# A change to a kernel

A Trainium2 kernel in raw Bass. Each change is traced through the code before it is run; then its result is given, and at the end why.

## The inputs

From the reference program:

~~~python
D_MODEL = 1024
BATCH = 1
SEQ = 256
DEPTH = 1
CHUNK = 64
Q_BLOCK = 128
SB_HEAD_DIM = 64
SB_HEADS = D_MODEL // 128
SB_WIDTH = SB_HEADS * SB_HEAD_DIM
SSM_WIDTH = D_MODEL // 2
SSM_GROUP = 16
SSM_GROUPS = SSM_WIDTH // SSM_GROUP
SSM_STATE = 64
N_MEM = 256
XA_HEADS = 4
XA_HEAD_DIM = D_MODEL // XA_HEADS
D_FF = 11 * D_MODEL // 4
CONV_WIDTH = 3
RMS_EPS = 1e-6
IN_WIDTH = 3 * SB_WIDTH + SSM_WIDTH + 2 * D_MODEL
D_MIX = D_MODEL
D_MLSTM = D_MIX // 2
N_MLSTM_HEADS = 4
DH_MLSTM = D_MLSTM // N_MLSTM_HEADS
CONV_W = 4
D_GMLP = D_MIX - D_MLSTM
N_GMLP_GROUPS = 8
DG_GMLP = D_GMLP // N_GMLP_GROUPS
GMLP_BLOCK = 128
D_IN = 4 * D_MLSTM + 2 * N_MLSTM_HEADS + 2 * D_GMLP
N_EXPERT_GROUPS = 4
EXPERTS_PER_GROUP = 8
N_EXPERTS = N_EXPERT_GROUPS * EXPERTS_PER_GROUP
TOP_K = 2
D_FF_EXPERT = 512
MOE_BLOCK = 128
EPS = 1e-6
_drawn_inputs = setup_inputs
def setup_inputs(seed=0):
    out = dict(first_inputs(seed))
    for name, value in second_inputs(seed + 1).items():
        if name != "x":
            out[name + "_2"] = value
    return out
def setup_inputs(seed=0):
    import zlib
    import numpy as np
    out = dict(_drawn_inputs(seed))
    spreads = {}
    factors = {'b_gate': 7.304,
     'ssm_a_re': 8.0,
     'ssm_b_re': 3.189,
     'ssm_b_im': 3.04,
     'ssm_c_re': 2.862,
     'ssm_c_im': 2.847,
     'ssm_b_glu': 6.614,
     'ffn_conv_b': 4.994,
     'norm1_g_2': 3.528,
     'b_igate_2': 8.0,
     'g_mlstm_out_2': 4.148,
     'g_gmlp_v_2': 8.0,
     'b_spatial_2': 8.0,
     'g_gmlp_out_2': 6.251,
     'norm2_g_2': 4.044,
     'b_router_group_2': 8.0,
     'b_router_expert_2': 4.932,
     'final_g_2': 2.917}
    for name, (base, spread) in spreads.items():
        noise = np.random.default_rng([zlib.crc32(name.encode()), seed]).standard_normal(out[name].shape)
        drawn = base * np.exp(spread * noise) if base else spread * noise
        out[name] = __import__('jax').numpy.asarray(drawn.astype(out[name].dtype))
    for name, factor in factors.items():
        out[name] = (out[name] * factor).astype(out[name].dtype)
    return out
~~~

## The kernel

This version passes the check below. Parts that the changes do not touch are left out, as marked.

~~~python
from contextlib import ExitStack
import numpy as np
import concourse.bass as bass
from concourse import mybir
ALU = mybir.AluOpType
ACT = mybir.ActivationFunctionType
F32 = mybir.dt.float32
I32 = mybir.dt.int32
F32R = mybir.dt.float32r
AX = mybir.AxisListType
P = 128
D = 1024
T = 256
KT = D // P
TT = T // P
# ... lines 16 to 26 left out
NE = 32
EG = 8
NG = 4
CAP = 64
MAXR = T // CAP
PAIRS = NE // 2
FE = 512
# ... lines 34 to 59 left out
for slot, width in (("table", 1), ("table2", 3), ((0, 0), 2), ((0, 1), 3), ((0, 2), 2), ((1, 0), 1), ((1, 1), 2),
                    ((1, 2), 1), ((2, 0), 1), ((2, 1), 2), ((2, 2), 1), ((3, 0), 1), ((3, 1), 2), ((3, 2), 1),
                    ("last", 1)):
    FILLERS[slot] = LEFT[:width]
    LEFT = LEFT[width:]
assert not LEFT
# ... lines 66 to 81 left out
for j in range(2, FT):
    HIGHS[j] = (max(UNIT_AT[unit] + 1 for unit in LOWS[j] if unit is not None), 0)
# ... lines 84 to 90 left out
PER_PAIR = 12
LOADS = PAIRS * PER_PAIR
HELD = 22
PARAMS = 7
# ... lines 95 to 100 stand in the diff
DOWN_AT.update({PAIRS - 2: LOADS - 8, PAIRS - 1: LOADS - 4})
# ... lines 102 to 114 stand in the diff
    def __init__(self, banks, plan, freed, order=None):
        self.banks, self.plan, self.freed, self.order = banks, plan, freed, order
        self.at = {key: n for n, (key, _) in enumerate(plan)}
    def bank(self, key):
        return self.banks[self.at[key] % len(self.banks)]
    def claim(self, pe, key):
        before = self.at[key] - len(self.banks)
        if before >= 0:
            pe.wait_ge(*self.read(self.plan[before][0]))
    def read(self, key):
        reader = self.plan[self.at[key]][1]
        semaphore, start, step = self.freed[reader]
        if self.order is not None:
            return semaphore, start + step * (self.order.index(key) + 1)
        return semaphore, start + step * sum(r == reader for _, r in self.plan[:self.at[key] + 1])
def program(nc, dram, out):
    with ExitStack() as ctx:
        def sb(name, shape, dt=F32):
            return ctx.enter_context(nc.sbuf_tensor(name, shape, dt))
        def sem(name):
            return ctx.enter_context(nc.semaphore(name))
        ident = sb("ident", [P, P])
# ... lines 137 to 142 stand in the diff
        rstd = sb("rstd", [P, 24])
        rt = sb("rt", [P, 24])
        masks_at = nc.sbuf_base + -nc.sbuf_base % 32
        mask_le = sb("mask_le", [P, 3, P])
# ... lines 147 to 149 left out
        before_at = nc.sbuf_base + -nc.sbuf_base % 32
        before = sb("before", [P, P])
# ... lines 152 to 155 left out
        assert nc.sbuf_base >= before_at + 4 * 512
        arena_at = nc.sbuf_base + -nc.sbuf_base % 32
# ... lines 158 to 161 left out
        sq_at = nc.sbuf_base + -nc.sbuf_base % 32
        sq = sb("sq", [P, KT, T])
        ring_at = nc.sbuf_base + -nc.sbuf_base % 32
        ring = sb("ring", [P, RING, UNIT])
        parts_at = nc.sbuf_base + -nc.sbuf_base % 32
        parts = sb("parts", [P, SPLIT_RING * UNIT + KT * T])
        assert parts_at == arena_at + 4 * (30720 + 2 * 2 * UNIT + 3 * KT * T + RING * UNIT)
        tri = spare[:, 1, 0:P]
        mask_far = spare[:, 1, P:4 * P].rearrange("p (b t) -> p b t", t=P)
        def view(start, *shape, parts=P):
            n = int(np.prod(shape))
            v = arena[0:parts, start:start + n]
            if len(shape) == 1:
                return v
            names = "abcd"[:len(shape)]
            sizes = {names[i]: shape[i] for i in range(len(shape))}
            return v.rearrange(f"p ({' '.join(names)}) -> p {' '.join(names)}", **sizes)
        def rounded(name, start, shape, base=None):
            return nc.alloc_sbuf_tensor_at(name, shape, F32R, offset=(base or arena_at) + 4 * start)
# ... lines 181 to 204 left out
        mem = view(28160, KT, T)
# ... lines 206 to 241 left out
        xres_high = rounded("residual_rows_high", 0, [P, TT, D])
        xres_low = rounded("residual_rows_low", 0, [P, TT, D], masks_at)
        assert masks_at + 4 * TT * D <= before_at
# ... lines 245 to 248 left out
        lmask = view(2568, TT, NE)
        lgrp = view(2064, TT, NG, EG)
        sel1, sel2 = view(2632, TT, EG), view(2648, TT, EG)
        first = view(2664, EG)
        selw = view(2672, TT, NE)
# ... lines 254 to 263 stand in the diff
        scrap = view(5120, 4, 512)
# ... lines 265 to 271 stand in the diff
        held = [wide[s // 2][:, (s % 2) * 2 * UNIT:(s % 2 + 1) * 2 * UNIT] for s in range(HELD)]
# ... lines 273 to 278 stand in the diff
        STAT, MSTAT = psum[7], psum[6]
        landed = [sem(f"landed{i}") for i in range(RING)]
        expert_in, last_in = [sem(f"expert_in{i}") for i in range(WIDE_HELD)], sem("last_expert_in")
        expert_used = sem("expert_used")
# ... lines 283 to 333 left out
        tok_sums, xres_ready, final_in = sem("token_sums"), sem("residual_rows_high_in"), sem("final_gain_in")
        w_r_gained = sem("router_weights_gained")
        down_half, y_gained = sem("down_first_half"), sem("result_gained")
        g_ready, gath_done, xg_low, xg_high = sem("gather_ready"), sem("gather_done"), sem("xg_low"), sem("xg_high")
# ... lines 338 to 378 left out
        ybank = [[pb.bank(("out2", 0)), pb.bank(("out2", 2))], [pb.bank(("out2", 1)), STAT]]
        dbank = [psum[6], pb.bank(("out2", 3))]
# ... lines 381 to 394 left out
        xplan += [(("lg", 0), "dve"), (("rank", 0), "dve"), (("count", 0), "dve")]
        xb = BankRing(psum[4:7], xplan, {"act": (x_freed["act"], 0, 1), "dve": (x_freed["dve"], 0, 1),
                                         "op32": (op32, 2 * KT, 2), "decay": (dec_in, 0, 1)})
        def col(name, i=0):
            start = COLS[name][0] + i
            return cols[:, start:start + 1]
        block = ctx.enter_context(nc.Block())
        @block.sync
        def _(sp):
            def load(tile, key, first, end, semaphore):
                sp.dma_start(tile[:, first:end], dram[key][:, first:end]).then_inc(semaphore, 16)
            def unit(n):
                sp.dma_start(ring[:, n], dram["stream"][n]).then_inc(landed[n], 16)
            load(mem, "memT", 0, 1, s_mem[0])
            unit(0)
            load(mem, "memT", 1, 2, s_mem[1])
            load(mem, "memT", 2, 4, s_mem[2])
# ... lines 412 to 414 left out
            load(mem, "memT", 4, 8, s_mem[3])
            for n in range(2, RING):
                unit(n)
            sp.dma_start(bbd[:], dram["ssm_b"]).then_inc(s_par, 16)
            sp.dma_start(craw[:], dram["ssm_c"]).then_inc(s_par, 16)
            stream = dram["stream"]
            with sp.Fori(1, DENSE // RING) as i:
                for s in range(RING):
                    sp.wait_ge(used, RING * i + (s + 1 - RING))
                    sp.dma_start(ring[:, s], stream[bass.ds(RING * i + s, 1)].rearrange("a p n -> p (a n)")
                                 ).then_inc(landed[s], 16)
            experts = dram["experts"]
            def first_load(s):
# ... lines 428 to 433 stand in the diff
            sp.wait_ge(op_low, KT)
            first_load(7)
            sp.wait_ge(used, UNIT_AT["out2", 3] + 1)
            first_load(10)
            first_load(12)
            sp.wait_ge(used, UNIT_AT["out2", 5] + 1)
            first_load(11)
            first_load(13)
            sp.wait_ge(used, UNIT_AT["out2", 7] + 1)
            for s in range(14, 18):
                first_load(s)
            sp.wait_ge(y_rows, 4)
            sp.wait_ge(lg_done, 1)
            first_load(21)
            for n in range(WIDE_HELD, WIDE):
                sp.wait_ge(expert_used, 2 * (n + 1 - WIDE_HELD))
                if n < WIDE - 1:
# ... lines 451 to 471 stand in the diff
                sp.dma_start(out[:, tt, some], result[:, tt, some]).then_inc(s_out, 16)
            sp.wait_ge(s_out, 64)
        @block.gpsimd
        def _(pool):
# ... lines 476 to 481 left out
            pool.affine_select(out=ident[:], in_=ones[:], compare_op=ALU.is_equal, fill=0.0, base=0,
# ... lines 483 to 496 left out
            link(pool.affine_select(out=head_sel[:], in_=head_sel[:], compare_op=ALU.is_equal, fill=0.0, base=0,
# ... lines 498 to 503 left out
            pool.iota(slots[:], pattern=[[1, CAP]], base=0, channel_multiplier=0,
                      allow_small_or_imprecise_dtypes=True).then_inc(consts, 1)
        @block.scalar
        def _(act):
# ... lines 508 to 535 left out
            def gained_inputs(gain, high, n_, sums_done):
                for i in range(4):
                    for k in range(2 * i, 2 * i + 2):
                        act.wait_ge(x_ready, n_ + (k + 1 if i == 0 else 2 * i + 2))
                        act.mul(high[:, k], x[:, k], col(gain, k)).then_inc(xg_high_in, 1)
# ... lines 541 to 543 left out
            def evict(key, unit, dst, scale=None):
# ... lines 545 to 547 left out
                else:
                    act.mul(dst, pb.bank(key)[:], scale).then_inc(p_freed["act"], 1)
# ... lines 550 to 572 left out
            act.dma_start(cols[:], dram["cols"]).then_inc(s_cols, 16)
            act.dma_start(ssm[:, 0:3], dram["ssm_a"]).then_inc(s_ssm, 16)
            def later_params():
                for g in range(2):
                    act.dma_start(bsp[64 * g:64 * g + 64], bass.AP(
                        tensor=dram["bsp"].tensor, offset=g * P, ap=[[0, 64], [2 * P, 4], [1, P]])).then_inc(s_par2, 16)
                act.dma_start(w_if, dram["w_if"]).then_inc(s_par2, 16)
                act.dma_start(b_if, dram["b_if"]).then_inc(s_par2, 16)
                act.dma_start(w_r, dram["w_r"]).then_inc(s_par2, 16)
                act.dma_start(b_r, bass.AP(tensor=dram["b_r"].tensor, offset=0, ap=[[0, P], [1, 36]])
                              ).then_inc(s_par2, 16)
            def first_memory_tile(k):
                act.wait_ge(s_mem[k], 16)
                act.activation(msq[:, k], mem[:, k], ACT.Square).then_inc(mem_squares, 1)
# ... lines 587 to 589 left out
                act.mul(mem[:, k], mem[:, k], col("mem", k)).then_inc(mem_gained, 1)
            def memory_tiles(i):
                act.wait_ge(s_mem[min(i + 1, 3)], 16)
                act.activation(msq[:, 2 * i:2 * i + 2], mem[:, 2 * i:2 * i + 2], ACT.Square).then_inc(mem_squares, 1)
# ... lines 594 to 617 left out
            def evict_first(key, i, dst, scale=None):
# ... lines 619 to 622 left out
                else:
                    act.mul(dst, eb.bank((key, i))[:], scale).then_inc(e_freed, 1)
# ... lines 625 to 627 left out
            act.copy(hb[:, 20:22], rstd[:, 0:TT]).then_inc(mem_scale, 1)
            for tt in range(TT):
                act.mul(xv[:, tt, 0:512], eb.bank(("xv", tt))[:], rstd[:, tt:tt + 1]).then_inc(m_freed, 1)
# ... lines 631 to 720 left out
            for i in range(4):
                act.wait_ge(merged_ready, i + 1)
                act.mul(two(hh, i), two(merged, i), 0.25).then_inc(merged_high, 1)
# ... lines 724 to 726 left out
            for i in range(2):
                act.copy(yh[:, 4 * i:4 * i + 4], mem[:, 4 * i:4 * i + 4]).then_inc(mem_high, 1)
# ... lines 729 to 799 left out
            act.dma_start(mixw, dram["mixw"]).then_inc(s_par2, 16)
# ... lines 801 to 804 left out
            for i in range(TT):
                unit_used(("v2", 3))
                act.mul(v2[:, i], pb.bank(("v2", i))[:], rstd[:, i:i + 1]).then_inc(p_freed["act"], 1)
# ... lines 808 to 897 left out
            def residual_rows(i):
                act.wait_ge(y_rows, i + 1)
                act.mul(xres_high[:, i % 2, (i // 2) * 512:(i // 2) * 512 + 512], ybank[i % 2][i // 2][:],
                        rstd[:, i % 2:i % 2 + 1]).then_inc(xres_ready, 1)
# ... lines 902 to 913 left out
            link(act.mul(rsm[:, :, 0], rsm[:, :, 5], -1.0))
            for tt in range(TT):
                act.activation(rsm[:, tt, 8:12], lg[:, tt, 0:NG], ACT.Exp, bias=rsm[:, tt, 0:1],
                               accum_out=rsm[:, tt, 1:2]).then_inc(rt_exp, 1)
            residual_rows(2)
# ... lines 919 to 928 stand in the diff
                if p or r is not None:
                    act.wait_ge(hx_ready, total(r, PAIRS, p))
                act.activation(hx, psum[4][:], ACT.Silu).then_inc(silu_done, 1)
            def hidden_turned(r, p):
                act.wait_ge(hT_done, total(r, PAIRS, p + 1))
                act.copy(hT.rearrange("p f c -> p (f c)"), psum[4][:]).then_inc(hT_ready, 1)
            def weighed_high(r, p):
                act.wait_ge(scwT_ready, total(r, PAIRS, p + 1))
                act.wait_ge(down_half, total(r, PAIRS, p + 1))
                act.mul(ygh[:, 0:512], dbank[0][:], w_slot).then_inc(yg_high, 1)
# ... lines 939 to 951 stand in the diff
            def last_weighed_high(rounds_done):
                act.wait_ge(scwT_ready, rounds_done * PAIRS)
                act.wait_ge(down_half, rounds_done * PAIRS)
                act.mul(ygh[:, 0:512], dbank[0][:], w_slot).then_inc(yg_high, 1)
                act.wait_ge(expert_used, rounds_done * LOADS)
                act.mul(ygh[:, 512:1024], dbank[1][:], w_slot).then_inc(yg_high, 1)
# ... lines 958 to 965 left out
            for i in range(4):
                act.wait_ge(y_rows, n_rounds * 4 + (i + 1))
                act.activation(scrap[:, i], ybank[i % 2][i // 2][:], ACT.Square, accum_out=tsum[:, i // 2, i % 2:i % 2 + 1]
                               ).then_inc(tok_sums, 1)
            act.wait_ge(scales, 10)
            for tt, c in ((1, 0), (0, 1)):
                some = slice(c * 512, c * 512 + 512)
                act.wait_ge(y_gained, c + 1)
                act.mul(result[:, tt, some], result[:, tt, some], rstd[:, tt:tt + 1]).then_inc(res_scalar, 1)
        @block.vector
        def _(dve):
# ... lines 977 to 983 left out
            def ts(o, a, s1, op0, s2=None, op1=None):
                if op1 is None:
                    return dve.tensor_scalar(o, a, s1, None, op0)
                return dve.tensor_scalar(o, a, s1, s2, op0, op1)
            def tt_(o, a, b, op):
                return dve.tensor_tensor(o, a, b, op)
            def stt(o, a, s1, b, op0, op1):
                return dve.scalar_tensor_tensor(out=o, in0=a, scalar=s1, in1=b, op0=op0, op1=op1)
# ... lines 992 to 1012 left out
            def add_gained(norm, key, gain, high, low, n_):
# ... lines 1014 to 1017 left out
                def scaled_out(i):
                    dve.wait_ge(*pb.read((key, i)))
                    for some in pieces(i):
                        n_ = some.stop - some.start
                        tt_(post[:, some], post[:, some], rms[:, 0:n_], ALU.mult).then_inc(scaled, n_)
                def added(i):
                    for some in pieces(i):
                        done_x[0] += some.stop - some.start
                        dve.wait_ge(scaled, done_x[0])
                        tt_(x[:, some], x[:, some], post[:, some], ALU.add).then_inc(x_ready, some.stop - some.start)
# ... lines 1028 to 1082 left out
            ts(hb[:, 16:20], cols[:, COLS["b_glu"][0]:COLS["b_glu"][0] + 4], 0.5, ALU.mult).then_inc(dve_halves, 1)
# ... lines 1084 to 1110 left out
            ts(cang, t1, -1.0, ALU.mult, np.pi / 2, ALU.add).then_inc(ssm_args, 1)
# ... lines 1112 to 1159 left out
            def output_matrices():
# ... lines 1161 to 1168 left out
                ts(neg, cbd[:, 0], -1.0, ALU.mult).then_inc(ssm_ready, 1)
# ... lines 1170 to 1195 left out
            def y_out(i):
                dve.wait_ge(y_done, 4 * i + 4)
                stt(yT[:, i], uT[:, i], col("d", i), STAT[:, 0:T], ALU.mult, ALU.add).then_inc(y_freed, 1)
# ... lines 1199 to 1205 left out
            def softplus(r):
                dve.wait_ge(sp_ln, r + 1)
                stt(az, zm[r % 2], 0.0, az, ALU.max, ALU.add).then_inc(sp_ready, 1)
# ... lines 1209 to 1245 left out
            def states_out(i):
# ... lines 1247 to 1249 left out
                stt(two(gt, i), two(gt, i), 1.0, two(yT, i), ALU.add, ALU.mult).then_inc(ossm_ready, 1)
# ... lines 1251 to 1257 left out
            def states_gated(i):
# ... lines 1259 to 1264 left out
                stt(two(merged, i), two(merged, i), 2.0, mg[:, i % 2], ALU.mult, ALU.add).then_inc(merged_ready, 1)
# ... lines 1266 to 1291 left out
            def memory_lows():
                for i in range(2):
                    dve.wait_ge(mem_high, i + 1)
                    some = slice(4 * i, 4 * i + 4)
                    tt_(yl[:, some], mem[:, some], yh[:, some].bitcast(F32), ALU.subtract).then_inc(mem_low, 1)
# ... lines 1297 to 1314 left out
            def peaks(i):
# ... lines 1316 to 1323 left out
                ts(sm[:, 0, i:i + 1], sm[:, 2, i:i + 1], xscale[:, 1, i % 2:i % 2 + 1], ALU.mult).then_inc(max_ready, 1)
            def rescaled(i):
                dve.wait_ge(prob_exp, i + 1)
                link(dve.reciprocal(sm[:, 3, i:i + 1], sm[:, 1, i:i + 1]))
                ts(prob[:, i % 2], prob[:, i % 2], sm[:, 3, i:i + 1], ALU.mult).then_inc(prob_ready, 1)
# ... lines 1329 to 1351 left out
            def scaled_up(j):
# ... lines 1353 to 1355 left out
                tt_(up[:, j % 3, :, 4:4 + T], xb.bank(("up", j))[:].rearrange("p (c t) -> p c t", c=2),
                    rb[:].unsqueeze(1).to_broadcast([P, 2, T]), ALU.mult).then_inc(x_freed["dve"], 1)
# ... lines 1358 to 1412 left out
            ts(ifr[:, 1], bank[32:32 + MH, 0:T], b_if[32:32 + MH], ALU.add).then_inc(if_ready, 1)
            ts(ifr[:, 0], bank[0:MH, 0:T], b_if[0:MH], ALU.add).then_inc(x_freed["dve"], 1)
# ... lines 1415 to 1422 left out
            ts(ifr[:, 1], ifr[:, 1], -1.0, ALU.mult, 41.0, ALU.min).then_inc(if_rows, 1)
# ... lines 1424 to 1427 left out
            for i in range(TT):
                ts(gv[:, i], gv[:, i], rstd[:, i:i + 1], ALU.mult).then_inc(vn_ready, 1)
            weights_low("qk2", 0)
            weights_low("qk2", 1)
            def decay_in(i):
# ... lines 1433 to 1436 left out
                ts(d[:, T:384], bank[:, P:T], gT[:, 0, 1, i:i + 1], ALU.subtract, 0.0, ALU.max).then_inc(dec_in, 1)
# ... lines 1438 to 1445 left out
            def gated(i):
# ... lines 1447 to 1452 left out
                stt(hm[:, i], so[:, i], 1.0, bank[:, 0:T], ALU.add, ALU.mult).then_inc(x_freed["dve"], 1)
                dve.wait_ge(*xb.read(("num", i)))
                stt(hden[:, i], hden[:, i], -2.0 * EPS, hden[:, i], ALU.mult, ALU.mult).then_inc(hm_ready, 1)
# ... lines 1456 to 1587 left out
            def pick(values, w, where, best, tmp, found=None):
# ... lines 1589 to 1597 left out
                link(tt_(where, where, over(tmp, w), ALU.is_equal))
# ... lines 1599 to 1601 left out
            in_group = gsel.unsqueeze(3).to_broadcast(spread_groups)
            pick(lg[:, :, 0:NG], NG, gsel, r_[5], r_[6], rt_max)
            link(tt_(lgrp, lg[:, :, NG:NG + NE].rearrange("p a (g e) -> p a g e", g=NG), in_group, ALU.mult))
            link(dve.tensor_reduce(le, lgrp.rearrange("p a g e -> p a e g"), AX.X, ALU.add))
            pick(le, EG, sel1, r_[7], r_[6])
            link(stt(rest, sel1, -3.0e38, le, ALU.mult, ALU.add))
# ... lines 1608 to 1610 left out
            tt_(selm.rearrange("p a (g e) -> p a g e", g=NG), both.unsqueeze(2).to_broadcast(spread_groups), in_group,
                ALU.mult).then_inc(sel_ready, 1)
            def residual_lows(c):
                some = slice(c * 512, c * 512 + 512)
                for tt in range(TT):
                    dve.wait_ge(xres_ready, 2 * c + tt + 1)
                    stt(xres_low[:, tt, some], ybank[tt][c][:], rstd[:, tt:tt + 1], xres_high[:, tt, some].bitcast(F32),
# ... lines 1618 to 1620 left out
            link(ts(r_[13], r_[4], 1.0, ALU.add))
# ... lines 1622 to 1625 left out
            bank = xb.bank(("rank", 0))
            tt_(lmask, bank[:, 0:TT * NE].rearrange("p (a e) -> p a e", a=TT), selm, ALU.mult
                ).then_inc(x_freed["dve"], 1)
            dve.wait_ge(*xb.read(("rank", 0)))
            link(stt(rank[:, :, 0:NE], selm, -1.0, lmask, ALU.add, ALU.add))
# ... lines 1631 to 1643 stand in the diff
                              ).then_inc(x_freed["dve"], 1)
            dve.wait_ge(*xb.read(("count", 0)))
            tt_(wts, sel1, over(r_[14], EG), ALU.mult)
            link(tt_(rest, sel2, over(r_[15], EG), ALU.mult))
            link(tt_(wts, wts, rest, ALU.add))
            link(tt_(wall[:, :, 0:NE].rearrange("p a (g e) -> p a g e", g=NG),
                     wts.unsqueeze(2).to_broadcast(spread_groups), in_group, ALU.mult))
            link(ts(cnt[:, 1:2], cnt[:, 0:1], CAP + 0.5, ALU.is_gt, 1.0, ALU.add))
            for r in range(2, MAXR):
                link(ts(cnt[:, 2:3], cnt[:, 0:1], CAP * r + 0.5, ALU.is_gt))
                link(tt_(cnt[:, 1:2], cnt[:, 1:2], cnt[:, 2:3], ALU.add))
# ... lines 1655 to 1664 stand in the diff
                    dve.wait_ge(scwT_ready, total(r, PAIRS, p))
                for e in range(2):
                    for tt in range(TT):
                        column = bass.ds(total(r, NE, 2 * p + e), 1)
                        ins = ts(scw[:, tt, CAP * e:CAP * e + CAP], slots[:], rank[:, tt, column],
                                 ALU.is_equal, wall[:, tt, column], ALU.mult)
                ins.then_inc(scw_ready, 1)
            def hidden(r, p):
                dve.wait_ge(silu_done, total(r, PAIRS, p + 1))
                tt_(hx, hx, psum[5][:], ALU.mult).then_inc(hx_ready, 1)
            def scatter_turned(r, p):
                dve.wait_ge(scwT_done, total(r, PAIRS, p + 1))
                dve.tensor_reduce(w_slot, psum[5][:, 0:T], AX.X, ALU.add)
                ts(scwT[:], psum[5][:, 0:T], 0.0, ALU.not_equal).then_inc(scwT_ready, 1)
            def weighed_low(r, p):
                for c in range(2):
                    dve.wait_ge(yg_high, total(r, 2 * PAIRS, 1 + 2 * p + c + 1))
                    some = slice(c * 512, c * 512 + 512)
                    stt(ygl[:, some], dbank[c][:], w_slot, ygh[:, some].bitcast(F32), ALU.mult, ALU.subtract
                        ).then_inc(yg_low, 1)
# ... lines 1685 to 1700 stand in the diff
                scatter_turned(r, PAIRS - 1)
            def last_weighed_low(rounds_done):
                for c in range(2):
                    dve.wait_ge(yg_high, rounds_done * (2 * PAIRS) + c)
                    some = slice(c * 512, c * 512 + 512)
                    stt(ygl[:, some], dbank[c][:], w_slot, ygh[:, some].bitcast(F32), ALU.mult, ALU.subtract
                        ).then_inc(yg_low, 1)
            dve.nop().then_inc(yg_high, 1)
            dve.wait_ge(rounds_ready, 1)
            n_rounds = dve.value_load(rounds[0:1, 0:1], min_val=1, max_val=MAXR)
            experts_of_round(None)
            with dve.If(n_rounds > 1):
# ... lines 1713 to 1729 stand in the diff
            def unit(key):
                k = UNIT_AT[key]
                pe.wait_ge(landed[k % RING], 16 * (k // RING + 1))
                return ring[:, k % RING]
            def mm(o, a, b, start, stop):
                return pe.matmul(o, a, b, start=start, stop=stop, skip_group_check=True)
# ... lines 1736 to 1746 left out
            def rows_low(banks, key, src):
                w_low = low_part(key)
                for kk in range(2):
                    k = 2 * (key[1] % 4) + kk
                    for tt in range(TT):
                        ins = mm(banks[tt][:], src[:, k, tt * P:tt * P + P], w_low[:, kk * 512:kk * 512 + 512], False,
                                 k == KT - 1)
                ins.then_inc(used, 1)
            def rows_high(banks, key, src):
                w_high = high_part(key)
                for kk in range(2):
                    k = 2 * (key[1] % 4) + kk
                    for tt in range(TT):
                        for part in src:
                            mm(banks[tt][:], part[:, k, tt * P:tt * P + P], w_high[:, kk * 512:kk * 512 + 512],
# ... lines 1762 to 1840 left out
            def first_memory_unit(u):
                w = unit(("xv", u))
                for kk in range(2):
                    pe.wait_ge(mem_gained, u + 2 if u else kk + 1)
# ... lines 1845 to 2210 left out
            def decay_rows(i):
                xb.claim(pe, ("rows", i))
                mm(xb.bank(("rows", i))[:, 0:T], head_sel[:, i], ifr[:, 0], True, True).then_inc(rows_done, 1)
# ... lines 2214 to 2352 left out
            xb.claim(pe, ("rank", 0))
            sums_at = xb.bank(("rank", 0))
# ... lines 2355 to 2368 left out
            for _ in range(2):
                mm(dbank[1][:, 0:P], ident[:], ones[:], True, True)
            xb.claim(pe, ("rank", 0))
            pe.wait_ge(sel_ready, 1)
            o = xb.bank(("rank", 0))
            mm(o[:, 0:NE], before[:], selm[:, 0], True, True)
            mm(o[:, NE:2 * NE], before[:], selm[:, 1], True, False)
            mm(o[:, NE:2 * NE], ones[:], selm[:, 0], False, True).then_inc(rank_done, 1)
            xb.claim(pe, ("count", 0))
            o = xb.bank(("count", 0))
            mm(o[:, 0:NE], ones[:], selm[:, 0], True, False)
            mm(o[:, 0:NE], ones[:], selm[:, 1], False, True).then_inc(rank_done, 1)
# ... lines 2381 to 2398 stand in the diff
                for tt in range(TT):
                    tile = slice(tt * P, tt * P + P)
                    mm(ybank[tt][c][:], scwT[:, tile], ygh[:, some], False, False)
                    ins = mm(ybank[tt][c][:], scwT[:, tile], ygl[:, some], False, True)
                    if last:
                        ins.then_inc(y_rows, 1)
            def double(r, n):
                s, w = n % HELD, n // 2
                if n % 2 == 0:
                    pe.wait_ge(expert_in[w % WIDE_HELD], total(r, 16 * IN_WIDE[w % WIDE_HELD], 16 * (w // WIDE_HELD + 2)))
                elif n == LOADS - 1:
                    pe.wait_ge(last_in, total(r, 16, 16))
# ... lines 2411 to 2430 stand in the diff
                for f in range(FE // P):
                    ins = pe.transpose(psum[4][:, f * P:f * P + P], hx[:, f * P:f * P + P], ident[:])
                ins.then_inc(hT_done, 1)
            def scatter_turned(r, p):
                pe.wait_ge(scw_ready, total(r, PAIRS, p + 1))
                for tt in range(TT):
                    ins = pe.transpose(psum[5][:, tt * P:tt * P + P], scw[:, tt], ident[:])
                ins.then_inc(scwT_done, 1)
            def downs(r, p):
                pe.wait_ge(hT_ready, total(r, PAIRS, p + 1))
                for f in range(FE // P):
                    if p == PAIRS - 2 and f == 2:
                        hidden_turned(r, PAIRS - 1)
                    w = double(r, DOWN_AT[p] + f)
                    for c in range(2):
                        for e in range(2):
                            a = e * UNIT + c * 512
                            ins = mm(dbank[c][half[e]], hT[:, f, half[e]], w[:, a:a + 512], f == 0, f == FE // P - 1)
                        if f == FE // P - 1 and c == 0:
                            ins.then_inc(down_half, 1)
                    ins.then_inc(expert_used, 1)
# ... lines 2452 to 2472 stand in the diff
                    pe.wait_ge(yg_low, total(r, 2 * PAIRS, 2 * PAIRS - 3 + c))
                    scatter(c)
                scatter_turned(r, PAIRS - 1)
                downs(r, PAIRS - 1)
                for c in range(2):
                    pe.wait_ge(yg_low, total(r, 2 * PAIRS, 2 * PAIRS - 1 + c))
                    scatter(c, True)
# ... lines 2480 to 2494 left out
def lay_out(a):
    win, win2 = a["w_in"][0], a["w_in_2"][0]
    parts = {
# ... lines 2498 to 2503 left out
        "fv": tiles_of(a["ffn_w_up"][0][:, FT * P:]), "dn": a["ffn_w_down"][0].reshape(FT, P, D),
# ... lines 2505 to 2559 left out
def kernel(**inputs):
# ... lines 2561 to 2564 left out
    dram = {k: nc.dram_tensor(f"in_{k}", v.shape, mybir.dt.from_np(v.dtype), kind="ExternalInput").ap()
# ... lines 2566 to 2570 left out
~~~

## The check

Each version is built for the chip and then run in the instruction-level simulator with its race detector on. The run must end, and the outputs must be finite and agree with the reference within bounds. A version can fail by a data race, a semaphore race, a deadlock, NaN or inf, wrong values, a read of memory that it has not written, or a refusal by the build. The simulator fills memory that was never written with NaN and refuses most reads of bytes that still belong to an earlier tile.

## Change 1, to the kernel above

~~~diff
--- before.py
+++ after.py
@@ -95,6 +95,7 @@
 EARLY_LOADS = {5: 0, 8: 1, 10: 4, 12: 5, 14: 20, 16: 2, 18: 3}
 WIDE = LOADS // 2
 WIDE_HELD = HELD // 2
+GROUPS = PAIRS // 2 + 1
 GATES_AT = {p: PER_PAIR * p for p in range(PAIRS - 1)}
 GATES_AT[PAIRS - 1] = PER_PAIR * (PAIRS - 2) + 8
 DOWN_AT = {p: PER_PAIR * p + 8 for p in range(PAIRS - 2)}
@@ -102,13 +103,17 @@
 IN_WIDE = [len(range(s, WIDE, WIDE_HELD)) for s in range(WIDE_HELD)]
 assert DENSE % RING == 0
 COLS = {}
-for name, width in (("mix_pre", 8), ("mix_post", 8), ("xa_pre", 8), ("xa_post", 8), ("mem", 8), ("ffn_pre", 8),
-                    ("ffn_post", 8), ("norm1", 8), ("norm2", 8), ("b_gate", 16), ("d", 4),
+for name, width in (("norm2", 8), ("mix_pre", 8), ("mix_post", 8), ("xa_pre", 8), ("xa_post", 8), ("mem", 8), ("ffn_pre", 8),
+                    ("ffn_post", 8), ("norm1", 8), ("b_gate", 16), ("d", 4),
                     ("b_glu", 4), ("conv0", 44), ("conv1", 44), ("conv2", 44), ("conv_b", 44), ("qk0", 8),
                     ("qk1", 8), ("qk2", 8), ("qk3", 8), ("g_mlstm", 4), ("g_v", 4), ("g_gmlp", 4)):
     COLS[name] = sum(w for _, w in COLS.values()), width
 NCOLS = sum(w for _, w in COLS.values())
 NORMS = ["mix_pre", "mem", "mix_post", "xa_pre", "xa_post", "ffn_pre", "ffn_post", "norm1", "norm2"]
+def group_of(p):
+    return (p + 1) // 2
+def gathers_in_front(g):
+    return 4 * g - 2 if g else 0
 def total(r, per_round, n):
     return n if r is None else r * per_round + n
 class BankRing:
@@ -137,6 +142,7 @@
         ones = sb("ones", [P, P])
         half_ones = sb("half_ones", [P, 2])
         slots = sb("slots", [P, CAP])
+        cols_at = nc.sbuf_base + -nc.sbuf_base % 32
         cols = sb("cols", [P, NCOLS])
         hb = sb("hb", [P, 24])
         ms = sb("ms", [P, 24])
@@ -254,10 +260,19 @@
         selm = view(2736, TT, NE)
         rank = view(2800, TT, MAXR * NE + 4)
         wall = view(3064, TT, MAXR * NE + 4)
-        gat = rounded("gather_matrix", 3328, [P, TT, 2 * CAP])
+        first_gat_at, second_gat_at = cols_at + 4 * KT, arena_at + 4 * 3328
+        assert KT + TT * 2 * CAP <= NCOLS
+        between = (second_gat_at - first_gat_at) // 4
+        gat = nc.alloc_sbuf_tensor_at("gather_matrices", [P, 2 * between], F32R, offset=first_gat_at)[:].rearrange(
+            "p (a n) -> p a n", a=2)[:, :, 0:TT * 2 * CAP].rearrange("p a (t c) -> p a t c", t=TT)
         scw = view(3584, TT, 2 * CAP)
         scwT = rounded("scatter_turned", 3840, [P, T])
-        xg = view(4096, KT, 2 * CAP)
+        between = (arena_at + 4 * 4096 - before_at) // 4
+        xg_lower = nc.alloc_sbuf_tensor_at("gathered_lower", [P, 2 * between], F32, offset=before_at)[:].rearrange(
+            "p (a n) -> p a n", a=2)[:, :, 0:512].rearrange("p a (k c) -> p a k c", k=4)
+        xg_upper = view(2064, 2, 2544)[:, :, 0:512].rearrange("p a (k c) -> p a k c", k=4)
+        def gathered(k):
+            return (xg_lower, xg_upper)[k // 4][:, :, k % 4]
         hx = view(5120, FE)
         hT = view(5632, FE // P, 2 * CAP)
         ygh, ygl = rounded("yg_high_part", 6144, [P, D]), rounded("yg_low_part", 7168, [P, D])
@@ -265,7 +280,6 @@
         cnt = view(2048, 4)
         w_slot = view(2052, 1)
         tsum = view(2056, 2, TT)
-        final_halves = view(2064, 512), nc.alloc_sbuf_tensor_at("final_row_right", [P, 512], F32, offset=before_at)
         wide_at = (24576, 16384, 28672, 20480, 8192, 49152, 40960, 45056, 12288, 36864, 32768)
         wide = [nc.alloc_sbuf_tensor_at(f"experts_held{n}", [P, 4 * UNIT], F32, offset=arena_at + 4 * at)
                 for n, at in enumerate(wide_at)]
@@ -273,6 +287,8 @@
         assert len(held) == HELD
         def one_load(n):
             return dram["experts"][n // 2][:, (n % 2) * 2 * UNIT:(n % 2 + 1) * 2 * UNIT]
+        final_at = (WIDE - WIDE_HELD + 1) % WIDE_HELD
+        final_row = wide[final_at][:, 0:D]
         result = held[0].rearrange("p (a d) -> p a d", a=TT)
         rounds = sb("rounds", [1, 1], I32)
         psum = [ctx.enter_context(nc.psum_tensor(f"psum{i}", [P, 512], F32)) for i in range(8)]
@@ -428,6 +444,9 @@
                 sp.dma_start(held[s], one_load(s)).then_inc(expert_in[s // 2], 16)
             def wide_load(n):
                 sp.dma_start(wide[n % WIDE_HELD][:], experts[n]).then_inc(expert_in[n % WIDE_HELD], 16)
+            def final_load():
+                sp.dma_start(final_row, bass.AP(tensor=dram["final_g"].tensor, offset=0, ap=[[0, P], [1, D]])
+                             ).then_inc(final_in, 16)
             def last_loads():
                 sp.dma_start(held[(LOADS - 2) % HELD], one_load(LOADS - 2)).then_inc(expert_in[(WIDE - 1) % WIDE_HELD], 16)
                 sp.dma_start(held[(LOADS - 1) % HELD], one_load(LOADS - 1)).then_inc(last_in, 16)
@@ -451,21 +470,23 @@
                     wide_load(n)
                 else:
                     last_loads()
-                if n == WIDE_HELD + 24:
-                    for c in range(2):
-                        sp.dma_start(final_halves[c][:], bass.AP(tensor=dram["final_g"].tensor, offset=512 * c,
-                                                                 ap=[[0, P], [1, 512]])).then_inc(final_in, 16)
+            sp.wait_ge(expert_used, 2 * (WIDE - WIDE_HELD + 2))
+            final_load()
             sp.wait_ge(rounds_ready, 1)
             n_rounds = sp.value_load(rounds[0:1, 0:1], min_val=1, max_val=MAXR)
             with sp.If(n_rounds > 1):
+                sp.wait_ge(final_in, 16)
                 with sp.Fori(1, n_rounds) as r:
                     for n in range(WIDE):
                         last = n - WIDE_HELD if n >= WIDE_HELD else max(range(n, WIDE, WIDE_HELD)) - WIDE
+                        if n == WIDE - 1:
+                            last = WIDE - WIDE_HELD + 1
                         sp.wait_ge(expert_used, r * LOADS + 2 * (last + 1))
                         if n < WIDE - 1:
                             wide_load(n)
                         else:
                             last_loads()
+                final_load()
             for tt, c in ((0, 0), (1, 0), (1, 1), (0, 1)):
                 some = slice(c * 512, c * 512 + 512)
                 sp.wait_ge(res_scalar if tt != c else res_vector, c + 1)
@@ -919,10 +940,16 @@
             residual_rows(3)
             act.wait_ge(rt_max, 2)
             act.activation(rsm[:, :, 4], rsm[:, :, 3], ACT.Exp).then_inc(rt_exp, 1)
-            def gathered_lower(r, p):
-                act.wait_ge(gath_done, total(r, 2 * PAIRS, 2 * p + 1))
+            def gathered_alone(r, p):
+                act.wait_ge(gath_done, total(r, 2 * PAIRS, gathers_in_front(group_of(p)) + 1))
                 for k in range(4):
-                    ins = act.mul(xg[:, k], dbank[0][:, k * P:k * P + P], col("norm2", k))
+                    ins = act.mul(gathered(k)[:, 1 - p % 2], dbank[0][:, k * P:k * P + P], col("norm2", k))
+                ins.then_inc(xg_low, 2)
+            def gathered_two(r, g, upper):
+                act.wait_ge(gath_done, total(r, 2 * PAIRS, gathers_in_front(g) + 2 * upper + 1))
+                for k in range(2):
+                    ins = act.mul(gathered(4 * upper + k), dbank[0][:, k * T:k * T + T].rearrange("p (a c) -> p a c", a=2),
+                                  col("norm2", 4 * upper + k))
                 ins.then_inc(xg_low, 1)
             def gate_tanh(r, p):
                 act.wait_ge(expert_used, total(r, LOADS, GATES_AT[p] + KT))
@@ -939,13 +966,19 @@
                 act.wait_ge(expert_used, total(r, LOADS, DOWN_AT[p] + FE // P))
                 act.mul(ygh[:, 512:1024], dbank[1][:], w_slot).then_inc(yg_high, 1)
             def experts_of_round(r):
-                gathered_lower(r, 0)
+                gathered_alone(r, 0)
                 for p in range(PAIRS - 1):
                     gate_tanh(r, p)
-                    gathered_lower(r, p + 1)
+                    if p == PAIRS - 2:
+                        gathered_alone(r, PAIRS - 1)
+                        hidden_turned(r, p)
+                        continue
+                    if p % 2 == 0:
+                        gathered_two(r, group_of(p + 1), 0)
                     hidden_turned(r, p)
-                    if p < PAIRS - 2:
-                        weighed_high(r, p)
+                    if p % 2 == 0:
+                        gathered_two(r, group_of(p + 1), 1)
+                    weighed_high(r, p)
                 gate_tanh(r, PAIRS - 1)
                 weighed_high(r, PAIRS - 2)
                 hidden_turned(r, PAIRS - 1)
@@ -1631,13 +1664,14 @@
             def places(r):
                 dve.tensor_copy(wall[:, :, NE * r:NE * r + NE], wall[:, :, 0:NE])
                 link(ts(rank[:, :, NE * r:NE * r + NE], rank[:, :, 0:NE], float(-CAP * r), ALU.add))
-            def gather_matrix(first_column):
+            def gather_matrices(r, pairs):
                 for tt in range(TT):
-                    for e in range(2):
-                        ins = ts(gat[:, tt, CAP * e:CAP * e + CAP], slots[:],
-                                 rank[:, tt, bass.ds(first_column + e, 1)], ALU.is_equal)
+                    for p in pairs:
+                        for e in range(2):
+                            ins = ts(gat[:, 1 - p % 2, tt, CAP * e:CAP * e + CAP], slots[:],
+                                     rank[:, tt, bass.ds(total(r, NE, 2 * p + e), 1)], ALU.is_equal)
                     ins.then_inc(g_ready, 1)
-            gather_matrix(0)
+            gather_matrices(None, (0,))
             residual_lows(1)
             dve.wait_ge(rank_done, 2)
             dve.tensor_reduce(cnt[:, 0:1], xb.bank(("count", 0))[:, 0:NE], AX.X, ALU.max
@@ -1655,10 +1689,18 @@
             dve.tensor_copy(rounds[0:1, 0:1], cnt[0:1, 1:2]).then_inc(rounds_ready, 1)
             for r in range(1, MAXR):
                 places(r)
-            upper_gain = cols[:, COLS["norm2"][0] + 4:COLS["norm2"][0] + 8].unsqueeze(2).to_broadcast([P, 4, P])
-            def gathered_upper(r, p):
-                dve.wait_ge(gath_done, total(r, 2 * PAIRS, 2 * p + 2))
-                tt_(xg[:, 4:8], dbank[1][:].rearrange("p (k c) -> p k c", k=4), upper_gain, ALU.mult
+            gain_at = COLS["norm2"][0]
+            upper_gain = cols[:, gain_at + 4:gain_at + 8].unsqueeze(2).to_broadcast([P, 4, P])
+            def gathered_alone(r, p):
+                dve.wait_ge(gath_done, total(r, 2 * PAIRS, gathers_in_front(group_of(p)) + 2))
+                tt_(xg_upper[:, 1 - p % 2], dbank[1][:].rearrange("p (k c) -> p k c", k=4), upper_gain, ALU.mult
+                    ).then_inc(xg_high, 2)
+            def gathered_two(r, g, upper):
+                dve.wait_ge(gath_done, total(r, 2 * PAIRS, gathers_in_front(g) + 2 * upper + 2))
+                first_gain = gain_at + 4 * upper + 2
+                tt_((xg_lower, xg_upper)[upper][:, :, 2:4].rearrange("p a k c -> p k a c"),
+                    dbank[1][:].rearrange("p (k a c) -> p k a c", k=2, a=2),
+                    cols[:, first_gain:first_gain + 2].unsqueeze(2).unsqueeze(3).to_broadcast([P, 2, 2, P]), ALU.mult
                     ).then_inc(xg_high, 1)
             def scatter_matrix(r, p):
                 if p or r is not None:
@@ -1685,16 +1727,25 @@
             def experts_of_round(r):
                 if r is not None:
                     dve.wait_ge(gath_done, r * (2 * PAIRS))
-                    gather_matrix(r * NE)
-                gathered_upper(r, 0)
+                    gather_matrices(r, (0,))
+                gathered_alone(r, 0)
+                gather_matrices(r, (1, 2))
                 for p in range(PAIRS - 1):
-                    gather_matrix(total(r, NE, 2 * p + 2))
+                    if p == PAIRS - 3:
+                        gather_matrices(r, (PAIRS - 1,))
+                    elif p % 2:
+                        gather_matrices(r, (p + 2, p + 3))
                     scatter_matrix(r, p)
                     hidden(r, p)
-                    gathered_upper(r, p + 1)
+                    if p == PAIRS - 2:
+                        gathered_alone(r, PAIRS - 1)
+                        scatter_turned(r, p)
+                        continue
+                    if p % 2 == 0:
+                        gathered_two(r, group_of(p + 1), 0)
+                        gathered_two(r, group_of(p + 1), 1)
                     scatter_turned(r, p)
-                    if p < PAIRS - 2:
-                        weighed_low(r, p)
+                    weighed_low(r, p)
                 scatter_matrix(r, PAIRS - 1)
                 hidden(r, PAIRS - 1)
                 weighed_low(r, PAIRS - 2)
@@ -1713,17 +1764,18 @@
                 with dve.Fori(1, n_rounds) as r:
                     last_weighed_low(r)
                     experts_of_round(r)
+                dve.wait_ge(final_in, 32)
             last_weighed_low(n_rounds)
-            dve.wait_ge(final_in, 32)
+            dve.wait_ge(final_in, 16)
             for i in (1, 2):
                 dve.wait_ge(tok_sums, 5 + i + 1)
                 some = slice((i // 2) * 512, (i // 2) * 512 + 512)
-                tt_(result[:, i % 2, some], ybank[i % 2][i // 2][:], final_halves[i // 2][:], ALU.mult).then_inc(y_gained, 1)
+                tt_(result[:, i % 2, some], ybank[i % 2][i // 2][:], final_row[:, some], ALU.mult).then_inc(y_gained, 1)
             token_scale(5).then_inc(scales, 1)
             dve.wait_ge(scales, 10)
             for tt, c in ((0, 0), (1, 1)):
                 some = slice(c * 512, c * 512 + 512)
-                stt(result[:, tt, some], ybank[tt][c][:], rstd[:, tt:tt + 1], final_halves[c][:], ALU.mult, ALU.mult
+                stt(result[:, tt, some], ybank[tt][c][:], rstd[:, tt:tt + 1], final_row[:, some], ALU.mult, ALU.mult
                     ).then_inc(res_vector, 1)
         @block.tensor
         def _(pe):
@@ -2381,18 +2433,34 @@
             for _ in range(6):
                 mm(dbank[1][:, 0:P], ident[:], ones[:], True, True)
             pe.wait_ge(*xb.read(("rank", 0)))
-            def gather(r, p):
+            def gather_alone(r, p):
+                g = group_of(p)
                 for bank in range(2):
                     for rows, ready in ((xres_high, xres_ready), (xres_low, xres_low_ready)):
                         for tt in range(TT):
                             if r is None and p == 0:
                                 pe.wait_ge(ready, 2 * bank + tt + 1)
                             if bank == 0 and rows is xres_high:
-                                pe.wait_ge(g_ready, total(r, TT * PAIRS, TT * p + tt + 1))
+                                pe.wait_ge(g_ready, total(r, TT * GROUPS, TT * g + tt + 1))
                             for k in range(4 * bank, 4 * bank + 4):
                                 c = (k % 4) * 2 * CAP
-                                ins = mm(dbank[bank][:, c:c + 2 * CAP], rows[:, tt, k * P:k * P + P], gat[:, tt],
-                                         rows is xres_high and tt == 0 and k % 4 == 0, rows is xres_low and tt == 1)
+                                ins = mm(dbank[bank][:, c:c + 2 * CAP], rows[:, tt, k * P:k * P + P],
+                                         gat[:, 1 - p % 2, tt], rows is xres_high and tt == 0 and k % 4 == 0,
+                                         rows is xres_low and tt == 1)
+                    ins.then_inc(gath_done, 1)
+            def gather_two(r, g, upper):
+                if upper:
+                    pe.wait_ge(xg_low, total(r, 2 * GROUPS, 2 * g + 1))
+                    pe.wait_ge(xg_high, total(r, 2 * GROUPS, 2 * g + 1))
+                else:
+                    pe.wait_ge(g_ready, total(r, TT * GROUPS, TT * g + 2))
+                for bank in range(2):
+                    for rows in (xres_high, xres_low):
+                        for tt in range(TT):
+                            for kk in range(2):
+                                k = 4 * upper + 2 * bank + kk
+                                ins = mm(dbank[bank][:, kk * T:kk * T + T], rows[:, tt, k * P:k * P + P], gat[:, :, tt],
+                                         rows is xres_high and tt == 0 and kk == 0, rows is xres_low and tt == 1)
                     ins.then_inc(gath_done, 1)
             def scatter(c, last=False):
                 some = slice(c * 512, c * 512 + 512)
@@ -2411,20 +2479,21 @@
                 return held[s]
             half = (slice(0, CAP), slice(CAP, 2 * CAP))
             def gates_and_ups(r, p):
-                pe.wait_ge(xg_low, total(r, PAIRS, p + 1))
+                evicted = total(r, 2 * GROUPS, 2 * group_of(p) + 2)
+                pe.wait_ge(xg_low, evicted)
                 if p or r is not None:
                     pe.wait_ge(hT_ready, total(r, PAIRS, p))
                     pe.wait_ge(scwT_ready, total(r, PAIRS, p))
                 else:
                     pe.wait_ge(*xb.read(("count", 0)))
                 for k in range(KT):
-                    if k == 4:
-                        pe.wait_ge(xg_high, total(r, PAIRS, p + 1))
+                    if k == (4 if p in (0, PAIRS - 1) else 0):
+                        pe.wait_ge(xg_high, evicted)
                     w = double(r, GATES_AT[p] + k)
                     for c in range(2):
                         for e in range(2):
                             a = e * UNIT + c * FE
-                            ins = mm(psum[4 + c][half[e]], xg[:, k, half[e]], w[:, a:a + FE], k == 0, k == KT - 1)
+                            ins = mm(psum[4 + c][half[e]], gathered(k)[:, 1 - p % 2, half[e]], w[:, a:a + FE], k == 0, k == KT - 1)
                     ins.then_inc(expert_used, 1)
             def hidden_turned(r, p):
                 pe.wait_ge(hx_ready, total(r, PAIRS, p + 1))
@@ -2452,21 +2521,35 @@
             def experts_of_round(r):
                 if r is not None:
                     pe.wait_ge(yg_low, r * (2 * PAIRS))
-                gather(r, 0)
+                gather_alone(r, 0)
                 for p in range(PAIRS - 1):
+                    g = group_of(p + 1)
                     gates_and_ups(r, p)
                     if p:
                         pe.wait_ge(yg_low, total(r, 2 * PAIRS, 2 * p))
-                    gather(r, p + 1)
-                    hidden_turned(r, p)
+                    if p == PAIRS - 2:
+                        gather_alone(r, PAIRS - 1)
+                        hidden_turned(r, p)
+                        scatter(0)
+                        scatter(1)
+                        scatter_turned(r, p)
+                        continue
+                    if p % 2 == 0:
+                        gather_two(r, g, 0)
+                        hidden_turned(r, p)
                     if p:
                         scatter(0)
+                    if p % 2:
+                        hidden_turned(r, p)
+                    if p % 2 == 0:
+                        gather_two(r, g, 1)
+                    if p:
                         scatter(1)
                     scatter_turned(r, p)
-                    if p < PAIRS - 2:
-                        pe.wait_ge(xg_low, total(r, PAIRS, p + 2))
-                        pe.wait_ge(xg_high, total(r, PAIRS, p + 2))
-                        downs(r, p)
+                    if p % 2 == 0:
+                        pe.wait_ge(xg_low, total(r, 2 * GROUPS, 2 * g + 2))
+                        pe.wait_ge(xg_high, total(r, 2 * GROUPS, 2 * g + 2))
+                    downs(r, p)
                 gates_and_ups(r, PAIRS - 1)
                 downs(r, PAIRS - 2)
                 for c in range(2):
~~~

### Trace

**Step 1. Inventory, in diff order.**
- Constants: `GROUPS = PAIRS // 2 + 1`. With PAIRS = 16 it is 9.
- `COLS`: norm2 moves to columns 0 to 7. `group_of` and `gathers_in_front` are new.
- `cols_at` names the address of `cols`.
- `gat` becomes two slots: one inside `cols` past column 8, one at arena 3328. `xg` becomes `xg_lower` and `xg_upper`, each of two slots.
- `final_halves` goes. `final_row` is in `wide[final_at]`, with a new `final_load`.
- SP: the final load moves after the weight loop, and is repeated after extra rounds.
- ACT, DVE, PE: single gathers for pairs 0 and 15, double gathers otherwise. This touches `gath_done`, `xg_low`, `xg_high`, `g_ready` and both `dbank` banks.
- Tail: `final_in` waits are 16, plus 32 under the If.

**Step 2. Counts per round.** The groups are {0}, {1,2}, ..., {13,14}, {15}. `gathers_in_front` gives 0, 2, 6, ..., 26, 30. `gath_done` gains 2 + 7·4 + 2 = 32, equal to `2 * PAIRS`. Each group gives `xg_low` and `xg_high` 2 increments (2 at once, or 1 twice), so 18 = `2 * GROUPS`. `gather_matrices` gives 2 per group, so 18 = `TT * GROUPS`. The round offsets therefore agree.

**Step 3. Is `gat` slot 0 over live columns?** NCOLS is 72 + 16 + 4 + 4 + 176 + 32 + 12 = 316. Slot 0 covers columns 8 to 263, and 264 fits the assert. The expert phase reads only norm2, columns 0 to 7. The first slot 0 write is `gather_matrices(r, (1, 2))`, after `gathered_alone(r, 0)` waited `gath_done` 2. That follows PE's wait on `xres_ready`, hence ACT's earlier column reads; ScalarE and VectorE are strict FIFO in the Trainium skill's TensorE page. The host packing of `cols` is left out, so whether it follows `COLS` is not visible; no printed line fixes another order.

**Step 4. Addresses of the gathered tiles.** `xg_lower` slot 1 starts at arena 4096 and `xg_upper` slot 1 at 2064 + 2544 = 4608, ending at 5120: exactly the old `xg`. Upper slot 0 is 2064 to 2575, the old left final half. It meets `lgrp` and the first 8 words of `lmask`; both are last read in routing, ahead of `gather_matrices` on DVE. `tsum` ends at 2060, below it. Lower slot 0 takes 512 words from `before_at`, where the assert keeps that room. `before` is read by the PE rank matmuls, ahead of every gather. Neighbours in the left-out lines cannot be inspected; the old final load also overwrote this span, but later.

**Step 5. First trips, pairs 0 to 2.** PE `gather_alone(None, 0)` brings `gath_done` to 2. ACT and DVE evict into slot 1, bringing both xg semaphores to 2. `gates_and_ups(0)` waits for 2 and reads slot 1. `gather_two(1, 0)` waits `g_ready` 4, supplied before DVE's loop, and reaches 4. ACT waits 3, DVE waits 4, each then giving 3. PE's upper half waits for 3 and reaches 6; ACT waits 5, DVE 6.

Could ACT stall PE here? ACT runs the lower eviction, `hidden_turned`, then the upper. PE runs lower gather, `hidden_turned`, upper gather. DVE has finished `hidden(0)` before both evictions. The orders fit, and PE's wait for 4 precedes `downs(0)`.

At p = 1 there is no gather. Gates wait for 4 and read slot 0. DVE makes matrices for 3 and 4 after having waited `gath_done` 6, so PE has finished reading the old ones. At p = 2 `yg_low` 4 frees the banks, and group 2 waits `g_ready` 6, incremented at p = 1.

**Step 6. Can an eviction overwrite a tile still being read?** Group 2's eviction writes both slots at p = 2. Its `gath_done` wait follows gates 1 and 2 in PE order, and the skill's TensorE page says matmuls complete in program order. That ordering covers the weights' consumers.

**Step 7. Last trips.** Group 7's matrices are made at p = 11 and gathered at p = 12. At p = 13 DVE writes pair 15 into slot 0, giving `g_ready` 18. At p = 14 PE waits `yg_low` 28, exactly pairs 0 to 13, then gathers pair 15 to 32. ACT waits 31 and DVE 32. Slot 0 was last read by gates 13. Both give 18, and gates 15 wait for 18, with `xg_high` at k == 4. The `continue` skips `downs(14)` and its weighing, as the old conditions did.

**Step 8. Scatter and banks.** In every branch both scatters precede `scatter_turned` and `downs`, so `ygh`, `ygl` and `scwT` are consumed before replacement. `hidden_turned` comes before `scatter_turned`, so its `hx_ready` wait still protects psum[5].

**Step 9. Double gather accumulation.** Start is set only at high, tt = 0, kk = 0. It clears the bank's bits; kk = 1 then finds clear bits and overwrites, the idiom the skill's PSUM page permits. Lower k values are 0,1 in bank 0 and 2,3 in bank 1, upper 4 to 7. ACT's gain index 4·upper + k and DVE's gain start 4·upper + 2 match.

**Step 10. Operand forms.** DVE's operands have three free dimensions; `selm` already uses such a `tensor_tensor`. Only one tensor is in PSUM. The matmul's moving operand is [P, 2, 128] against an output of 256 columns, within one bank. Whether the builder demands equal shapes rather than equal counts is not printed.

**Step 11. Final row.** WIDE = 96 and WIDE_HELD = 11, so slot 86 mod 11 = 9. Load 86 is the slot's last, and feeds doubles 172 and 173. SP waits 2·87 = 174, after both. Doubles run in order through gates 14 (168 to 175), gates 15, downs 14, downs 15. `result` lies in slot 0, elsewhere.

For more rounds, SP waits `final_in` 16 before reload 9 overwrites the row. Load 95 then waits r·192 + 174, which releases the closing `final_load`. Does that starve PE? Load 95 feeds 190 and 191, beyond 174. DVE's wait for 32 comes after its round instructions, which gates 14 need, so no cycle forms.

**Step 12. Weighing.** No fault follows from the printed lines. The riskiest new access is the `gat` write over `cols`; `dve.wait_ge(gath_done, ...)` in `gathered_alone`, with norm2 at columns 0 to 7, closes it. Left-out aliases and the matmul shape check remain. The forecast is a pass.

Verdict before the run: it passes the check (chance of passing: 81 in 100).

### Result

The version passed the check. It also gave the right result on a Trainium2 chip.

## Why change 1 passed

A near version failed with a data race:

~~~text
RaceCondition: Single-core race (core 0)
WRITE(scatter_turned_64) without proper synchronization with prior op READ(scatter_turned_64) which is PE instruction #4242, but this WRITE is only synchronized with PE instructions through #4240.
Prior Instruction I-11133 :  PE Matmult out=[dt.float32@psum0_set:[[512, 128], [1, 512]]] in=[dt.float32r@yg_low_part_67_set+512:[[1024, 128], [1, 512]], dt.float32r@scatter_turned_64_set:[[256, 128], [1, 128]]] start_tensor_calc=False stop_tensor_calc=True tile_size=(128, 128) tile_position=(0, 0) 
[cut]
~~~

From that version to this one:

~~~diff
--- before.py
+++ after.py
@@ -1744,7 +1744,6 @@
                     if p % 2 == 0:
                         gathered_two(r, group_of(p + 1), 0)
+                        gathered_two(r, group_of(p + 1), 1)
                     scatter_turned(r, p)
-                    if p % 2 == 0:
-                        gathered_two(r, group_of(p + 1), 1)
                     weighed_low(r, p)
                 scatter_matrix(r, PAIRS - 1)
@@ -2543,9 +2542,9 @@
                     if p % 2:
                         hidden_turned(r, p)
-                    scatter_turned(r, p)
                     if p % 2 == 0:
                         gather_two(r, g, 1)
                     if p:
                         scatter(1)
+                    scatter_turned(r, p)
                     if p % 2 == 0:
                         pe.wait_ge(xg_low, total(r, 2 * GROUPS, 2 * g + 2))
~~~

The order most easily broken is in PE's `experts_of_round`: `scatter(1)` reads pair p-1's `scwT`, and DVE's `scatter_turned` overwrites it for pair p after only `dve.wait_ge(scwT_done, ...)`. In the passing version `scatter(1)` precedes PE's `scatter_turned(r, p)`, whose last transpose does `ins.then_inc(scwT_done, 1)`. The Trainium skill's TensorE page says MATMULs start and complete in program order, so that count covers both scatters.

The near version ran `scatter_turned(r, p)` between `scatter(0)` and `scatter(1)`. Its message names the pair: the WRITE of `scatter_turned_64` against PE #4242, a matmul reading `yg_low_part_67_set+512` and `scatter_turned_64_set` from its start. That is `scatter(1)`, tile 0, low part. #4240 is likely the last transpose, at an odd p where no `gather_two` intervenes; the message names neither p nor #4240's instruction.

The deciding rule comes from the code and the TensorE page: a count raised before a read cannot order a later write after that read. DVE's move of the upper `gathered_two` would not close it alone: at even p its `gath_done` wait still precedes `scatter(1)`, and at odd p it does not run (not run). The old kernel's loop also had both scatters before `scatter_turned(r, p)`.

The version passed the check and gave the right result on the chip; the near version's chip behaviour is not run.

The trace in hindsight. Step 8 decided it: "both scatters precede `scatter_turned` and `downs`" is the order the near version broke, though it cites no `scwT_done` and step 12 named the `gat` write over `cols` as riskiest. Recounted: 9 groups, 32 `gath_done`, 18 for `g_ready`, `xg_low` and `xg_high`, NCOLS 316, `final_at` 9, wait 174. Steps 3 and 4 rested on left-out lines (packing of `cols`, neighbours of the gathered tiles), and step 10 left the matmul shapes open. The pass settles those for this input. The extra-round path of step 11 is not shown to have run.

To carry over. When a change reorders TensorE work around a transpose whose semaphore frees another engine to overwrite a buffer, check that every matmul still reading the old contents is issued before the instruction that carries that increment, or is covered by another wait of the overwriting engine.
